# A change to a kernel

A Trainium2 kernel in Tile. Each change is traced through the code before it is run; then its result is given, and at the end why.

## The inputs

From the reference program:

~~~python
D_MODEL = 1024
BATCH = 1
SEQ = 1024
DEPTH = 1
DEC_BATCH = 1
DEC_SEQ = 32
PAST_LEN = 256
CHUNK = 64
GLA_HEADS = 4
GLA_DK = 64
GLA_DV = 128
GLA_LR = 16
GLA_GATE_TAU = 16.0
GDN_HEADS = 4
GDN_DK = 128
GDN_DV = 128
CONV_W = 4
GLA_QK = GLA_HEADS * GLA_DK
GLA_V = GLA_HEADS * GLA_DV
GDN_QK = GDN_HEADS * GDN_DK
GDN_V = GDN_HEADS * GDN_DV
GDN_QKV = 2 * GDN_QK + GDN_V
D_MIX = GLA_V + GDN_V
IN_SIZES = (GLA_QK, GLA_QK, GLA_V, GLA_LR, GLA_V, GDN_QKV, GDN_HEADS, GDN_HEADS, GDN_V)
N_IN = GLA_QK * 2 + GLA_V * 2 + GLA_LR + GDN_QKV + 2 * GDN_HEADS + GDN_V
PEER_HEADS = 8
PEER_QDIM = 256
PEER_HALF = PEER_QDIM // 2
N_KEYS = 128
N_EXPERTS = N_KEYS * N_KEYS
PEER_TOPK = 16
PEER_BLOCK = 256
NORM_EPS = 1e-6
kernel_name = "hymba_gla_gdn_peer_stream_step"
_drawn_inputs = setup_inputs
def setup_inputs(seed: int = 0) -> dict:
    key = jax.random.key(seed)
    ks = jax.random.split(key, 24)
    f32 = jnp.float32
    nrm = lambda k, shape, scale: jax.random.normal(k, shape, f32) * scale
    dt = jnp.exp(jax.random.uniform(ks[12], (DEPTH, GDN_HEADS), f32, math.log(1e-3), math.log(1e-1)))
    return {
        "x_prompt": nrm(ks[0], (BATCH, SEQ, D_MODEL), 1.0),
        "x_sample": nrm(ks[1], (DEC_BATCH, DEC_SEQ, D_MODEL), 1.0),
        "state_gla": nrm(ks[2], (DEPTH, DEC_BATCH, GLA_HEADS, GLA_DK, GLA_DV), 0.1),
        "state_gdn": nrm(ks[3], (DEPTH, DEC_BATCH, GDN_HEADS, GDN_DK, GDN_DV), 0.1),
        "state_gdn_conv": nrm(ks[4], (DEPTH, DEC_BATCH, CONV_W - 1, GDN_QKV), 1.0),
        "norm_mix_w": 1.0 + nrm(ks[5], (DEPTH, D_MODEL), 0.02),
        "w_in": nrm(ks[6], (DEPTH, D_MODEL, N_IN), D_MODEL ** -0.5),
        "gla_w_gk2": nrm(ks[7], (DEPTH, GLA_LR, GLA_QK), GLA_LR ** -0.5),
        "gla_b_gk": nrm(ks[8], (DEPTH, GLA_QK), 0.1),
        "gla_norm_w": 1.0 + nrm(ks[9], (DEPTH, GLA_DV), 0.02),
        "gdn_conv_w": nrm(ks[10], (DEPTH, CONV_W, GDN_QKV), CONV_W ** -0.5),
        "gdn_a_log": jnp.log(jax.random.uniform(ks[11], (DEPTH, GDN_HEADS), f32, 1.0, 16.0)),
        "gdn_dt_bias": jnp.log(jnp.expm1(dt)),
        "gdn_norm_w": 1.0 + nrm(ks[13], (DEPTH, GDN_DV), 0.02),
        "w_out": nrm(ks[14], (DEPTH, D_MIX, D_MODEL), D_MIX ** -0.5),
        "norm_ffn_w": 1.0 + nrm(ks[15], (DEPTH, D_MODEL), 0.02),
        "peer_wq": nrm(ks[16], (DEPTH, D_MODEL, PEER_HEADS * PEER_QDIM), D_MODEL ** -0.5),
        "peer_k1": nrm(ks[17], (DEPTH, PEER_HEADS, N_KEYS, PEER_HALF), PEER_HALF ** -0.5),
        "peer_k2": nrm(ks[18], (DEPTH, PEER_HEADS, N_KEYS, PEER_HALF), PEER_HALF ** -0.5),
        "peer_u": nrm(ks[19], (DEPTH, N_EXPERTS, D_MODEL), D_MODEL ** -0.5),
        "peer_v": nrm(ks[20], (DEPTH, N_EXPERTS, D_MODEL), D_MODEL ** -0.5),
        "norm_final_w": 1.0 + nrm(ks[21], (D_MODEL,), 0.02),
    }
def setup_inputs(seed=0):
    import zlib
    import numpy as np
    out = dict(_drawn_inputs(seed))
    spreads = {}
    factors = {'gla_norm_w': 6.87,
     'gdn_norm_w': 7.304,
     'norm_ffn_w': 8.0,
     'peer_wq': 4.343,
     'peer_k1': 4.385,
     'peer_k2': 4.439,
     'peer_u': 4.698,
     'peer_v': 4.214,
     'norm_final_w': 2.745}
    for name, (base, spread) in spreads.items():
        noise = np.random.default_rng([zlib.crc32(name.encode()), seed]).standard_normal(out[name].shape)
        drawn = base * np.exp(spread * noise) if base else spread * noise
        out[name] = __import__('jax').numpy.asarray(drawn.astype(out[name].dtype))
    for name, factor in factors.items():
        out[name] = (out[name] * factor).astype(out[name].dtype)
    return out
~~~

## The kernel

This version passes the check below. Parts that the changes do not touch are left out, as marked.

~~~python
from contextlib import ExitStack, nullcontext
from itertools import chain
import numpy as np
import concourse.bass as bass
import concourse.tile as tile
from concourse import mybir
from concourse._compat import with_exitstack
from concourse.masks import make_identity
F32 = mybir.dt.float32
F32R = mybir.dt.float32r
I32 = mybir.dt.int32
U8 = mybir.dt.uint8
U16 = mybir.dt.uint16
# ... lines 14 to 17 left out
P = 128
D = 1024
KB = D // P
SEQ = 1024
DEC = 32
NT = SEQ // P
# ... lines 24 to 26 left out
NCAND = 50
LENS = [16, 8, 5, 4, 3, 2, 2, 2]
OFFS = [0, 16, 24, 29, 33, 36, 38, 40, 42, 43, 44, 45, 46, 47, 48, 49]
PROJ = [[0, 1, "S"], [2, 3, 4], [5, 6, 7]]
GROUPS = [[0], [1, "S"], [2, 3], [4, 5], [6, 7]]
DENSE = [2, 3, 4, 5]
CB = 4
OB = 2
# ... lines 35 to 40 stand in the diff
WB = 2
UB = 3
VB = 5
NG = NT + 1 - len(DENSE)
WDB = 3
# ... lines 46 to 50 left out
def bc(ap, shape):
    return ap.to_broadcast(shape)
@with_exitstack
def layer_kernel(ctx: ExitStack, tc: tile.TileContext, A: dict):
    nc = tc.nc
    mm = nc.tensor.matmul
    const = ctx.enter_context(tc.tile_pool(name="const", bufs=1))
# ... lines 58 to 63 stand in the diff
    mc = mctx.enter_context(tc.tile_pool(name="mc", bufs=1))
    mx = mctx.enter_context(tc.tile_pool(name="mx", bufs=1))
    nbank = [0]
    def bank(name, stream=None):
        if stream is None:
            nbank[0] += 1
            stream = ("rt", "gla", "rt", "gla", "gdA", "gdB")[nbank[0] % 6]
        return psum.tile([P, 512], F32, name=name, tag=stream, bufs=1 if stream in ("gdA", "gdB") else 2)
# ... lines 72 to 80 left out
    tri = mc.tile([P, P], F32, name="tri")
    nc.gpsimd.memset(tri, 1.0)
    nc.gpsimd.affine_select(out=tri, in_=tri, pattern=[[1, P]], base=0, channel_multiplier=-1,
                            compare_op=ALU.is_ge, fill=0.0)
    stc = mc.tile([P, P], F32, name="stc")
    nc.gpsimd.memset(stc, 1.0)
    nc.gpsimd.affine_select(out=stc, in_=stc, pattern=[[-1, P]], base=-1, channel_multiplier=1,
                            compare_op=ALU.is_ge, fill=0.0)
    iota128 = const.tile([P, P], F32, name="iota128")
    nc.gpsimd.iota(iota128, pattern=[[1, P]], base=0, channel_multiplier=0,
# ... lines 91 to 95 left out
    nc.vector.tensor_scalar(noffs, offs, -1.0, 1.0, op0=ALU.mult, op1=ALU.add)
# ... lines 97 to 100 left out
    def ntok(t):
        return DEC if t == "S" else P
    xres, h2d, xdram = {}, {}, {}
    MD = sum(ntok(t) for t in DENSE)
    dcol = {t: i * P for i, t in enumerate(DENSE)}
    h2Td = dram.tile([P, KB, MD], F32, name="h2Td")
    where, d_sm, d_qk, d_cv, d_tm = {}, [], [], [], []
    for g, ts in enumerate(PROJ):
        for i, t in enumerate(ts):
            where[t] = g, i
        n = i * P + ntok(t)
        d_sm.append(dram.tile([64, n], F32, name=f"d_sm{g}"))
        d_qk.append(dram.tile([P, 4, n], F32, name=f"d_qk{g}"))
# ... lines 114 to 123 stand in the diff
            junk = gp.tile([P, D], F32, name="rs_junk", tag="vg", bufs=VB)
        nc.scalar.activation(junk[:n], x, AF.Square, accum_out=ss[:n])
        return inverse_rms(ss, n, pool)
    def inverse_rms(ss, n, pool):
        r = pool.tile([P, 1], F32, name="rs_r", bufs=3)
        nc.scalar.activation(r[:n], ss[:n], AF.Ln, bias=eps[:n], scale=1.0 / D)
        nc.scalar.activation(r[:n], r[:n], AF.Exp, scale=-0.5)
        return r
    def transpose_rows(dst, off, src, n, halves=(0, 1), stream=None):
        for half in halves:
            p = bank("ptr", stream)
# ... lines 135 to 151 left out
    for g, ts in enumerate(PROJ):
        aA.append(mc.tile([P, len(ts), 4], F32, name=f"aA{g}"))
        egA.append(mc.tile([P, len(ts), 12], F32, name=f"egA{g}"))
        nrA.append(mc.tile([P, len(ts), 20], F32, name=f"nrA{g}"))
# ... lines 156 to 159 left out
    def frame_gates(g, p1, smT, dtb, nexa):
# ... lines 161 to 166 left out
        for i0, i1, n in pieces(g):
# ... lines 168 to 171 left out
        S3 = [P, ni, 4]
        x = p1.tile(S3, F32, name="gx")
# ... lines 174 to 192 left out
    def frame_norms(g, p1, ss, ib):
        ni = len(PROJ[g])
        nr = nrA[g]
        for i0, i1, n in pieces(g):
            nc.vector.tensor_scalar(ss[:n, i0:i1], ss[:n, i0:i1], EPS, None, op0=ALU.add)
        ln = p1.tile([P, ni, 8], F32, name="lnn")
        nc.scalar.activation(ln, ss, AF.Ln)
        nc.scalar.activation(nr[:, :, 0:4], ln[:, :, 0:4], AF.Exp, scale=-0.5)
        nc.scalar.activation(nr[:, :, 8:12], ln[:, :, 4:8], AF.Exp, scale=0.5)
        nc.vector.tensor_scalar(nr[:, :, 0:4], nr[:, :, 0:4], 128 ** -0.5, None, op0=ALU.mult)
        nc.vector.tensor_tensor(nr[:, :, 4:8], nr[:, :, 0:4], nr[:, :, 0:4], op=ALU.mult)
        nc.vector.tensor_tensor(ib, ib, ss[:, :, 4:8], op=ALU.mult)
        nc.vector.reciprocal(nr[:, :, 12:16], ib)
        nc.vector.tensor_scalar(nr[:, :, 16:20], nr[:, :, 12:16], -1.0, None, op0=ALU.mult)
    pk = {}
    def project(g):
        tiles = PROJ[g]
        ni = len(tiles)
        N = (ni - 1) * P + ntok(tiles[-1])
        first, last = g == 0, g == len(PROJ) - 1
        sample = tiles[-1] == "S"
        streams = ("pv", "pv", "gla", "gla", "rt", "gdA", "gdB") if first else ("pv",)
        turn = [0]
        def pbank(name):
            turn[0] += 1
            return bank(name, streams[turn[0] % len(streams)])
        xin = []
        for t in tiles:
            x = rt.tile([P, D], F32, name="x", tag="xr", bufs=2)
            nc.sync.dma_start(x[:ntok(t)], A["xs"] if t == "S" else A["xp"][t * P:(t + 1) * P, :])
            xin.append(x)
            if t == tiles[0]:
                nmix = rt.tile([P, D], F32, name="nmix", tag="wqb", bufs=4)
                nc.sync.dma_start(nmix, bass.AP(tensor=A["nmix"].tensor, offset=A["nmix"].offset, ap=[[0, P], [1, D]]))
        hh = p1.tile([P, KB, 3 * P], F32R, name="hh")
        hl = p1.tile([P, KB, 3 * P], F32R, name="hl")
        def chunk(src):
            w = rt.tile(list(src.shape), F32, name="w", tag="wqb", bufs=4)
            nc.sync.dma_start(w, src)
            wh = p1.tile(list(src.shape), F32R, name="wh", tag="wh", bufs=WB)
            wl = p1.tile(list(src.shape), F32R, name="wl", tag="wl", bufs=WB)
            return split(wh, wl, w)
# ... lines 235 to 242 stand in the diff
            for half in range(2):
                p = pbank("ptr")
                for j in range(4):
                    b = (half * 4 + j) * P
                    nc.tensor.transpose(p[:, j * P:j * P + n], x[:n, b:b + P], ident[:n, :n])
                ks = slice(half * 4, half * 4 + 4)
                split(hh[:, ks, i * P:i * P + n], hl[:, ks, i * P:i * P + n],
                      p.rearrange("p (j t) -> p j t", j=4)[:, :, :n])
            yield None
        def by_channel(src):
            p = pbank("pcm")
            for kh in range(2):
                w = chunk(src[kh])
                for a, b in ((w[0], hh), (w[0], hl), (w[1], hh)):
                    for k in range(4):
                        mm(p[:, :N], a[:, k], b[:, kh * 4 + k, :N], start=b is hh and a is w[0] and kh + k == 0,
                           stop=a is w[1] and kh * 4 + k == KB - 1)
            return p
        def row_tile():
            return p1.tile([P, 3 * P], F32, name="row", bufs=2)
        if first:
            cw = pk["cw"] = p1.tile([P, 12, 4], F32, name="cw")
            nc.sync.dma_start(cw, A["convw"])
            pk["gw"] = p1.tile([P, 2, P], F32, name="gw")
# ... lines 267 to 269 left out
            pk["hist"] = p1.tile([P, 12, 3], F32, name="hist")
            nc.vector.memset(pk["hist"], 0.0)
            pk["tails"] = p1.tile([P, 12, 3], F32, name="tails")
            nc.sync.dma_start(pk["tails"], A["sconv"])
            pk["dtb"] = row_bcast("dtb", A["dtb"], 4, p1)
            nexa = pk["nexa"] = row_bcast("nexa", A["alog"], 4, p1)
            nc.scalar.activation(nexa, nexa, AF.Exp)
            nc.vector.tensor_scalar(nexa, nexa, -1.0, None, op0=ALU.mult)
# ... lines 278 to 284 left out
        ss = p1.tile([P, ni, 8], F32, name="ssn")
# ... lines 286 to 298 left out
        for u in range(16):
# ... lines 300 to 311 left out
            ci = p1.tile([P, 3 * P + 3], F32, name="ci", bufs=1)
# ... lines 313 to 334 left out
        for u in range(6):
            c, hf = divmod(u, 2)
            acc = [pbank("ptm") for _ in range((ni + 1) // 2)]
# ... lines 338 to 368 left out
    def inputs(t):
# ... lines 370 to 378 left out
        mixT[t] = rt.tile([P, KB, n], F32, name="mixT", tag="mixS" if t == "S" else "mixT", bufs=1 if t == "S" else 3)
        return gdn_free(t, cv), gla(t, qk, sml[:33])
    def by_token(t, c):
        n = ntok(t)
        g, c0 = where[t][0], where[t][1] * P
        x = mx.tile([P, 512], F32, name=f"tm{c}", tag="tm", bufs=TM)
        nc.sync.dma_start(x[:n], d_tm[g][c, c0:c0 + n, :])
        return x
    def mtile(t, shape, name, tag=None, bufs=1):
        if t != "S":
            return mx.tile(shape, F32, name=name, tag=tag or name, bufs=bufs)
        tag = "s_" + (f"{tag}_{int(np.prod(shape[1:]))}" if tag in ("w1k", "w2k") else name)
        return sp.tile(shape, F32, name=name, tag=tag, bufs=SB.get(tag, 1))
    def out_proj(tiles):
        for t in tiles:
            xres[t] = rt.tile([P, D], F32, name="xr", bufs=2)
            nc.sync.dma_start(xres[t][:ntok(t)], A["xs"] if t == "S" else A["xp"][t * P:(t + 1) * P, :])
        for half in range(8):
            w = rt.tile([P, KB, P], F32, name="wch", tag="wqb", bufs=4)
            nc.sync.dma_start(w, A["wout"][half])
            for t in tiles:
                n = ntok(t)
                p = bank("pwo", "rt")
                for kb in range(KB):
                    mm(p[:n, :P], mixT[t][:, kb, :], w[:, kb, :], start=(kb == 0), stop=(kb == KB - 1))
                xs = xres[t][:n, half * P:(half + 1) * P]
                nc.vector.tensor_tensor(xs, xs, p[:n, :P], op=ALU.add)
            yield None
        for t in tiles:
            n = ntok(t)
            xdram[t] = dram.tile([n, D], F32, name=f"xd_{t}")
            nc.sync.dma_start(xdram[t], xres[t][:n])
    def route(tiles):
        offs = {}
        N = 0
        for t in tiles:
            offs[t] = N
            N += ntok(t)
# ... lines 417 to 435 stand in the diff
            p = bank("pq", "rt")
            for kb in range(KB):
                mm(p[:, :N], w[:, kb, :], h2T[:, kb, :], start=(kb == 0), stop=(kb == KB - 1))
            qb = rt.tile([P, N], F32, name="qb", bufs=2)
            nc.scalar.copy(qb, p[:, :N])
            ps = bank("psc", "rt")
            for i, t in enumerate(tiles):
                n = ntok(t)
                mm(ps[:n, i * P:(i + 1) * P], qb[:, offs[t]:offs[t] + n], w[:, KB, :], start=True, stop=True)
            for i, t in enumerate(tiles):
# ... lines 446 to 452 stand in the diff
                nc.vector.max(vt[t][:n, b, 8:16], sc2[:n])
                nc.vector.max_index(it[t][:n, b, 8:16], vt[t][:n, b, 8:16], sc2[:n])
            yield None
            if tiles == GROUPS[0] and (b + 1) % (16 // SP0) == 0:
                h = (b + 1) // 2
                yield from select(tiles[0], vt[tiles[0]], it[tiles[0]], h - 8 // SP0, h)
        if tiles != GROUPS[0]:
            chosen.extend((t, vt[t], it[t]) for t in tiles)
    def routing(tiles):
        yield from out_proj(tiles)
        yield from route(tiles)
    def gla(t, qk, glrT):
        n = ntok(t)
        st = "rt" if t == "S" else "gla"
        gv, g1 = by_token(t, 0), by_token(t, 1)
        if t == "S":
            S = mtile(t, [P, 2, P], "s1_S", tag="w1k", bufs=8)
            nc.sync.dma_start(S, A["sgla"].rearrange("(c two) d e -> (two d) c e", two=2))
        else:
            S = S1["P"]
        px = bank("pgx", st)
# ... lines 474 to 477 left out
        nc.vector.scalar_tensor_tensor(la[:n], xg[:n], -1.0, xg[:n], op0=ALU.mult, op1=ALU.min)
# ... lines 479 to 481 left out
        pg = bank("pgc", st)
# ... lines 483 to 489 left out
        nc.vector.tensor_tensor(qe, qk[:, 0:2], eG, op=ALU.mult)
        pr = bank("pgr", st)
# ... lines 492 to 501 left out
        for lv in range(-1, n.bit_length() - 1):
            if lv < 0:
                qh, kh = qk[:, 0:2], qk[:, 2:4]
            else:
# ... lines 506 to 515 left out
                for c in range(2):
                    nc.vector.tensor_tensor(out=qh[:, c].rearrange("p (b x) -> p b x", x=s),
                                            in0=qk[:, c].rearrange("p (b x) -> p b x", x=2 * s)[:, :, s:],
                                            in1=E4[:, c, :, s:], op=ALU.mult)
                nc.vector.tensor_tensor(kh, qk[:, 2:4], E, op=ALU.mult)
            pa = [bank("pga0", st), bank("pga1", st)]
            w = n if lv < 0 else n // 2
# ... lines 523 to 525 left out
            for h in range(4):
                src = pa[h % 2][:n, (h // 2) * w:(h // 2 + 1) * w]
                dst, msk = att[:n, h, :], lmu[:n, (lv if lv >= 0 else 7), :n]
                if lv >= 0:
# ... lines 530 to 534 left out
        po = [bank("pgo0", st), bank("pgo1", st)]
# ... lines 536 to 543 left out
        pS = bank("pgs", st)
# ... lines 545 to 548 left out
        for c in range(2):
            nc.vector.scalar_tensor_tensor(S[:, c, :], S[:, c, :], eG[:, c, n - 1:n], pS[:, c * P:(c + 1) * P],
                                           op0=ALU.mult, op1=ALU.add)
        if t == "S":
            nc.sync.dma_start(A["o_gla_s"].rearrange("(c two) d e -> (two d) c e", two=2), S)
        transpose_rows(mixT[t], 0, mix, n, halves=[0], stream=st)
    def head_norm(n, o, rq, gate, mix=None):
        which = "A" if rq is None else "B"
# ... lines 557 to 563 stand in the diff
            nc.vector.tensor_tensor(ss[:n], ss[:n], rq[:n, 4:8], op=ALU.mult)
        nc.scalar.activation(ss[:n], ss[:n], AF.Ln, bias=eps[:n], scale=1.0 / 128)
        nc.scalar.activation(ss[:n], ss[:n], AF.Exp, scale=-0.5)
        if rq is not None:
            nc.vector.tensor_tensor(ss[:n], ss[:n], rq[:n, 0:4], op=ALU.mult)
        for h in range(4):
            nc.vector.scalar_tensor_tensor(mix[:n, h * P:(h + 1) * P], o[h],
                                           ss[:n, h:h + 1], gate[:n, h * P:(h + 1) * P],
                                           op0=ALU.mult, op1=ALU.mult)
        return mix
    def gdn_free(t, cv):
        n = ntok(t)
# ... lines 576 to 581 left out
        pd = bank("pdd", st)
# ... lines 583 to 586 left out
        nc.vector.tensor_tensor(out=dec[:n], in0=dec[:n], in1=bc(tri[:n, None, :n], [n, 4, n]), op=ALU.mult)
        yield None
        pc = bank("pdc", st)
# ... lines 590 to 593 left out
        for h in range(4):
            nc.vector.scalar_tensor_tensor(LT[:n, h, :], pc[:n, h * n:(h + 1) * n], br2[:n, h:h + 1],
                                           dec[:n, h, :], op0=ALU.mult, op1=ALU.mult)
        yield None
        pq = bank("pdq", st)
# ... lines 599 to 601 left out
        nc.vector.tensor_tensor(QK[:n], pq[:n, :4 * n].rearrange("p (h t) -> p h t", h=4), dec[:n], op=ALU.mult)
        def v3(p):
            return p[:n, :4 * n].rearrange("p (h t) -> p h t", h=4)
        X = mtile(t, [P, 4, n], "X", tag="w2k", bufs=W2)
        XT = mtile(t, [P, 4, n], "XT", tag="w2k", bufs=W2)
        idb = bc(ident[:n, None, :n], [n, 4, n])
        nlv = n.bit_length() - 1
        for lv in range(nlv):
            if lv == 0:
                ML = mtile(t, [P, 4, n], "ML", tag="w2k", bufs=W2)
                nc.vector.tensor_tensor(ML[:n], LT[:n], bc(lm0[:n, None, :n], [n, 4, n]), op=ALU.mult)
                nc.vector.tensor_tensor(XT[:n], idb, ML[:n], op=ALU.subtract)
                p = bank("pi0", st)
                for h in range(4):
                    nc.tensor.transpose(p[:n, h * n:(h + 1) * n], ML[:n, h, :], ident[:n, :n])
                nc.vector.tensor_tensor(X[:n], idb, v3(p), op=ALU.subtract)
                yield None
                continue
            s = 1 << lv
            p1 = bank("pi1", st)
# ... lines 622 to 628 stand in the diff
                xv = x[:n].rearrange("p h (b x) -> p (h b) x", x=2 * s)[:, :, half * s:(half + 1) * s]
                nc.vector.tensor_tensor(xv, xv, p[:n, :2 * n].rearrange("p (c x) -> p c x", x=s), op=ALU.subtract)
            yield None
            w = n // 2
            p23 = bank("pi2", st)
            p3, p2 = p23[:, :2 * n], p23[:, 2 * n:4 * n]
            if lv < nlv - 1:
                for h in range(4):
                    mm(p3[:n, h * w:(h + 1) * w], XT[:n, h, :], blk(T1[:n, h, :], 0), start=True, stop=True)
            for h in range(4):
                mm(p2[:n, h * w:(h + 1) * w], T1[:n, h, :], blk(XT[:n, h, :], 1), start=True, stop=True)
            if lv < nlv - 1:
# ... lines 641 to 644 left out
    def gdn_state(t):
        n = ntok(t)
        if t == "S":
            S = mx.tile([P, 4, P], F32, name="s2_S", tag="w2k", bufs=W2)
            nc.sync.dma_start(S, A["sgdn"].rearrange("h d e -> d h e"))
        else:
            S = S2["P"]
# ... lines 652 to 655 left out
        pk = bank("pdk", "gdB")
        for h in range(4):
            nc.tensor.transpose(pk[:n, h * P:(h + 1) * P], cv[:, 4 + h, :], ident)
        kt = mx.tile(H4, F32, name="kt", tag="w2k", bufs=W2)
        nc.scalar.copy(kt[:n], pk[:n].rearrange("p (h d) -> p h d", h=4))
        yield None
        pv = bank("pdv", "gdB")
        for h in range(4):
            nc.tensor.transpose(pv[:n, h * P:(h + 1) * P], cv[:, 8 + h, :], ident)
        vy = mx.tile(H4, F32, name="vy", tag="w2k", bufs=W2)
        nc.vector.tensor_tensor(vy[:n], pv[:n].rearrange("p (h d) -> p h d", h=4),
                                bc(nr[:n, 8:12, None], [n, 4, P]), op=ALU.mult)
# ... lines 668 to 672 left out
        for h in range(4):
            nc.vector.scalar_tensor_tensor(ry[:n, h, :], p[:n, h * P:(h + 1) * P], eg[:n, h:h + 1], vy[:n, h, :],
                                           op0=ALU.mult, op1=ALU.subtract)
        yield None
        py = bank("py", "gdB")
        for h in range(4):
            mm(py[:n, h * P:(h + 1) * P], XT[:n, h, :], ry[:n, h, :], start=True, stop=True)
        z = mx.tile(H4, F32, name="z", tag="w2k", bufs=W2)
        nc.vector.tensor_tensor(z[:n], py[:n].rearrange("p (h d) -> p h d", h=4), bc(nbr2[:n, :, None], [n, 4, P]),
                                op=ALU.mult)
        zd = mx.tile(H4, F32, name="zd", tag="w2k", bufs=W2)
        nc.vector.tensor_tensor(out=zd[:n], in0=z[:n], in1=bc(eg[:n, 4:8, None], [n, 4, P]), op=ALU.mult)
        yield None
        p = bank("pqs", "gdB")
        for h in range(4):
            mm(p[:n, h * P:(h + 1) * P], cv[:, h, :], S[:, h, :], start=True, stop=True)
        o = mx.tile([P, 512], F32, name="od", tag="w2k", bufs=W2)
        o3 = o.rearrange("p (h d) -> p h d", h=4)
        nc.vector.tensor_tensor(o3[:n], p[:n].rearrange("p (h d) -> p h d", h=4), bc(eg[:n, 0:4, None], [n, 4, P]),
                                op=ALU.mult)
        yield None
        p = bank("pqz", "gdB")
        for h in range(4):
            mm(p[:n, h * P:(h + 1) * P], QK[:n, h, :], z[:n, h, :], start=True, stop=True)
        nc.vector.tensor_tensor(o[:n], o[:n], p[:n], op=ALU.add)
        yield None
        p = bank("pds", "gdB")
        for h in range(4):
            mm(p[:, h * P:(h + 1) * P], kt[:n, h, :], zd[:n, h, :], start=True, stop=True)
        for h in range(4):
            nc.vector.scalar_tensor_tensor(S[:, h, :], S[:, h, :], eg[:, 8 + h:9 + h], p[:, h * P:(h + 1) * P],
                                           op0=ALU.mult, op1=ALU.add)
# ... lines 705 to 707 left out
        head_norm(n, [o[:n, h * P:(h + 1) * P] for h in range(4)], nr, g2, o)
        yield None
        transpose_rows(mixT[t], 0, o, n, halves=[1], stream="gdB")
    def select(t, vt, it, h0=0, h1=8):
        n, H = ntok(t), h1 - h0
# ... lines 713 to 729 stand in the diff
            nc.vector.max(scv[:n, h, 8:16], ca2[:n])
            nc.vector.max_index(pos[:n, h, 8:16], scv[:n, h, 8:16], ca2[:n])
# ... lines 732 to 752 stand in the diff
            if q < 8:
                nc.vector.copy_predicated(base, M4[:, q - 1], bc(offs[:n, q - 1:q, None], S3))
# ... lines 755 to 766 stand in the diff
        nc.scalar.copy(i2, T[:, :, :, 0])
        if t not in DENSE:
            row_numbers(t, hs)
# ... lines 770 to 785 stand in the diff
    def mark_end():
        running[0] = False
        yield None
# ... lines 789 to 795 stand in the diff
        for i, x in enumerate((ff[:n, 0, :], ff[:n, 1, :], gate[:n])):
            nc.tensor.transpose(p[:, i * n:(i + 1) * n], x, ident[:n, :n])
        fw = gx.tile([P, 3, P], F32, name="gmf")
        nc.scalar.copy(fw[:, :, :n], p[:, :3 * n].rearrange("p (a t) -> p a t", a=3))
        f1, f2, gT = [fw[:, i, :] for i in range(3)]
        for ch in range(n // GT):
            st = gx.tile([P, P, GT], F32, name="gst", bufs=2)
            for q in range(GT // 4):
                t0 = ch * GT + q * 4
                Aq = gx.tile([P, 4, P], F32, name="gA", tag="gab", bufs=6)
                Bq = gx.tile([P, 4, P], F32, name="gB", tag="gab", bufs=6)
                nc.vector.tensor_tensor(Bq, bc(iota128[:, None, :], [P, 4, P]), bc(f2[:, t0:t0 + 4, None], [P, 4, P]),
                                        op=ALU.is_equal)
                nc.vector.tensor_tensor(Aq, bc(iota128[:, None, :], [P, 4, P]), bc(f1[:, t0:t0 + 4, None], [P, 4, P]),
# ... lines 810 to 812 left out
                pm = bank("pgm", ("gla", "gdA", "gla", "gdB")[q % 4])
# ... lines 814 to 819 left out
    def dense_in():
        M = MD
        hl = dn.tile([P, KB, M], F32R, name="hl")
        hh = dn.tile([P, KB, M], F32R, name="hh")
        hp = []
        for kb in range(KB):
            hx = dn.tile([P, M], F32, name="hx", tag="w", bufs=3)
# ... lines 827 to 833 stand in the diff
            G = dv.tile([P, M // GT, CB, GT], F32, name="G", bufs=2)
            if j > 0:
                nc.sync.dma_start(G, gd[:, j].rearrange("p c (b f) -> p c b f", b=CB))
            ws, vs = [], []
            for b in range(CB):
                blk = j * CB + b
                ux = dv.tile([P, KB, P], F32, name="ux", tag="vx", bufs=4)
                (nc.scalar if blk < 1 else nc.sync).dma_start(ux, A["ut"][blk])
                uh = dv.tile([P, KB, P], F32R, name="uh", bufs=2)
                ul = dv.tile([P, KB, P], F32R, name="ul", bufs=2)
                with tc.high_priority() if blk < 1 else nullcontext():
                    u = split(uh, ul, ux)
                w = dn.tile([P, M], F32, name="w", bufs=3)
                pD = bank("pD", "rt")
                for kb in range(KB):
                    mm3(pD, (u[0][:, kb, :], u[1][:, kb, :]), hp[kb], kb == 0, kb == KB - 1)
# ... lines 850 to 855 left out
                nc.vector.tensor_tensor(w3, w3, G[:, :, b, :], op=ALU.mult)
                wh = dv.tile([P, M], F32R, name="wh", bufs=CB)
                wl = dv.tile([P, M], F32R, name="wl", bufs=CB)
                ws.append(split(wh, wl, w))
                vx = dv.tile([P, D], F32, name="vx", tag="vx", bufs=4)
                nc.sync.dma_start(vx, vrows[blk])
# ... lines 862 to 869 stand in the diff
                for half in range(2):
                    p = bank("pV", ("gla", ("gdA", "gdB")[ti % 2])[half])
                    cs = slice(half * 512, (half + 1) * 512)
                    ts_ = slice(ti * P, (ti + 1) * P)
                    for b in range(CB):
                        mm3(p, [x[:, ts_] for x in ws[b]], [x[:, cs] for x in vs[b]], b == 0, b == CB - 1)
                    nc.vector.tensor_tensor(acc[ti][:, cs], acc[ti][:, cs], p, op=ALU.add)
        nf = dv.tile([P, D], F32, name="nfD", tag="vx", bufs=4)
        load_nfin(nf)
        for t, a in zip(DENSE, acc):
            final_norm(a, dv, nf)
            nc.sync.dma_start(A["yp"][t * P:(t + 1) * P, :], a)
    def load_nfin(dst):
        nc.sync.dma_start(dst, bass.AP(tensor=A["nfin"].tensor, offset=A["nfin"].offset, ap=[[0, P], [1, D]]))
    def final_norm(x, pool, nf):
        r = rms_scale(x, P, pool)
        nc.vector.scalar_tensor_tensor(x, x, r, nf, op0=ALU.mult, op1=ALU.mult)
    def idx_of(ap):
# ... lines 888 to 894 stand in the diff
    def prepare_rows(t):
        _, _, gate, ef, ei = picked[t]
        n = ntok(t)
        eiT = gs.tile([P, P], I32, name="eiT", bufs=NG)
        pe = bank("pe", "rt")
        nc.tensor.transpose(pe[:, :n], ef[:n], ident[:n, :n])
        nc.vector.tensor_copy(eiT[:, :n], pe[:, :n])
        if t == "S":
            ei, gate = spread(ei, "eiS", I32), spread(gate, "gateS", F32)
        return ei, eiT, gate
    def spread(x, name, dtype):
        y = gs.tile([P, DEC], dtype, name=name)
# ... lines 907 to 909 left out
    def u_phase(t, ei, eiT, gate):
        act = gs.tile([P, P], F32, name="act", bufs=2)
        h2 = ge.tile([P, D], F32, name="h2", bufs=1)
        slots = DEC if t == "S" else P
        if t == "S":
            for c in range(4):
                nc.sync.dma_start(h2[c * DEC:(c + 1) * DEC], h2d[t])
        else:
            nc.sync.dma_start(h2, h2d[t])
        yield None
        for k in range(slots):
            e = t == 0 or k % 4 < 3
            g = (ge if e else gp).tile([P, D], F32, name="ug", bufs=UB if e else 1)
            nc.gpsimd.indirect_dma_start(out=g, out_offset=None, in_=A["u"], in_offset=idx_of(ei[:, k:k + 1]))
            nc.vector.scalar_tensor_tensor(g, g, 1.0, h2, op0=ALU.mult, op1=ALU.mult,
                                           accum_out=act[:, k:k + 1])
            yield None
        with tc.high_priority():
            nc.scalar.activation(act[:, :slots], act[:, :slots], AF.Gelu_apprx_tanh)
            if t in EARLY:
                mixer_tables()
            nc.vector.tensor_tensor(act[:, :slots], act[:, :slots], gate[:, :slots], op=ALU.mult)
            wT = gs.tile([P, P], F32, name="wT", bufs=2)
            pw = bank("pw", "pv")
            if t == "S":
                for c in range(4):
                    cs = slice(c * DEC, (c + 1) * DEC)
                    mm(pw[cs, :DEC], act[:, :DEC], ident[:, cs], start=True, stop=True, tile_position=(0, c * DEC))
            else:
                nc.tensor.transpose(pw[:, :P], act, ident)
            nc.scalar.copy(wT[:, :ntok(t)], pw[:, :ntok(t)])
        ready[t] = eiT, wT
    def v_phase(t, more):
# ... lines 943 to 947 left out
            wd = gp.tile([P, 4, 32], F32, name="wd", bufs=WDB)
# ... lines 949 to 970 left out
        if t == "S":
            nc.gpsimd.memset(x, 0.0)
            for c in range(4):
                nc.sync.dma_start(x[c * 32:c * 32 + ns], xdram[t][c * ns:(c + 1) * ns])
        else:
            nc.sync.dma_start(x, xdram[t])
        for half in range(2):
            cs = slice(half * 512, (half + 1) * 512)
            nc.vector.tensor_tensor(x[:, cs], x[:, cs], pv[half], op=ALU.add)
        nf = gp.tile([P, D], F32, name="nf", tag="vg", bufs=VB)
# ... lines 981 to 987 left out
    def urgent(gen):
        while True:
# ... lines 990 to 993 left out
    def some(gen, n, pace=1):
        while n is None or n > 0:
            for _ in range(pace):
                if next(gen, 0) == 0:
                    return
            n = n and n - 1
            yield None
    def values(t, more):
        return urgent(v_phase(t, more))
    def weave(*gens):
        gens = [g for g in gens if g is not None]
        while gens:
            for g in list(gens):
                if next(g, 0) == 0:
                    gens.remove(g)
    ready = {}
    p1ctx = ExitStack()
    p1 = p1ctx.enter_context(tc.tile_pool(name="p1", bufs=1))
# ... lines 1012 to 1020 stand in the diff
        s = 1 << i
        nb = P // (2 * s)
        lm = lm0 if i == 0 else lmw
        nc.gpsimd.memset(lm, 1.0)
# ... lines 1025 to 1033 stand in the diff
                                        compare_op=ALU.is_ge, fill=0.0)
        nc.vector.tensor_copy(lmu[:, i, :], lm)
    nc.vector.tensor_copy(lmu[:, 7, :], ident)
    gk2 = mc.tile([33, 256], F32, name="gk2")
    nc.vector.memset(gk2, 0.0)
    nc.sync.dma_start(gk2[:16], A["gk2"])
    nc.sync.dma_start(gk2[32:33], A["bgk"])
    S1, S2 = {}, {}
    S1["P"] = mc.tile([P, 2, P], F32, name="s1_P")
    S2["P"] = mc.tile([P, 4, P], F32, name="s2_P")
# ... lines 1044 to 1049 stand in the diff
    for g, ks in COMING.items():
        for k in ks[1:]:
            coming[k] = coming[ks[0]]
    for k in range(NT + 1):
        parts = [selecting(), some(behind, BGN[k])]
        if k in coming:
            last = coming[k] is not coming.get(k + 1)
            parts.append(some(coming[k], None if last else 13, 1 if not last else CP))
        if k:
            parts.append(gdn_state(k - 1) if k != 2 else chain(gdn_state(1), gdn_state("S")))
# ... lines 1060 to 1065 left out
        weave(*parts)
        if k == 2:
            spctx.close()
            ge = ctx.enter_context(tc.tile_pool(name="ge", bufs=1, side="right", reuse_waits="tile"))
        if k in coming and last and k + 1 not in coming:
            p1ctx.close()
            gp = ctx.enter_context(tc.tile_pool(name="gp", bufs=1, side="right", reuse_waits="tile"))
        for g in GROUPS:
            if k and max(t for t in g if t != "S") == k - 1:
                if g is GROUPS[0]:
                    with tc.high_priority():
                        weave(routing(g))
                        weave(selecting())
                else:
                    behind = chain(behind, routing(g))
    nc.sync.dma_start(A["o_gla_p"].rearrange("(c two) d e -> (two d) c e", two=2), S1["P"])
    nc.sync.dma_start(A["o_gdn_p"].rearrange("h d e -> d h e"), S2["P"])
    mctx.close()
    gx = rctx.enter_context(tc.tile_pool(name="gx", bufs=1, reuse_waits="tile"))
    dn = ctx.enter_context(tc.tile_pool(name="dn", bufs=1, side="right", reuse_waits="tile"))
    running = [True]
# ... lines 1087 to 1096 stand in the diff
        prev = t
    weave(values(prev, True))
OUTS = dict(yp=(SEQ, D), ys=(DEC, D), o_gla_p=(4, 64, 128), o_gdn_p=(4, 128, 128), o_conv_p=(128, 12, 3),
            o_gla_s=(4, 64, 128), o_gdn_s=(4, 128, 128), o_conv_s=(128, 12, 3))
def prepare(x_prompt, x_sample, state_gla, state_gdn, state_gdn_conv, norm_mix_w, w_in, gla_w_gk2, gla_b_gk,
# ... lines 1102 to 1105 left out
    gq, gk, gv, glr, gg, dqkv, da, db, dz = [w[:, a:b] for a, b in zip(edges[:-1], edges[1:])]
    def rows(m):
        return m.reshape(KB, P, m.shape[1]).transpose(1, 0, 2)
    wc = np.concatenate([gq, gk, dqkv, gv, gg, dz], 1)
    wsm = np.zeros((D, P), w.dtype)
    wsm[:, 0:16], wsm[:, 36:40], wsm[:, 40:44] = glr, da, db
    def parts(m, k):
        return rows(m).reshape(P, KB // k, k, m.shape[1]).transpose(1, 0, 2, 3)
# ... lines 1114 to 1119 left out
    return dict(
# ... lines 1121 to 1123 left out
        nmix=np.asarray(norm_mix_w), nffn=np.asarray(norm_ffn_w), nfin=np.asarray(norm_final_w)[None],
# ... lines 1125 to 1128 left out
        wout=np.stack([rows(wo[:, i:i + P]) for i in range(0, D, P)]),
        wq=np.stack([np.concatenate([rows(wqm[:, b * P:(b + 1) * P]), k12[:, b:b + 1]], 1) for b in range(16)]),
        ut=np.asarray(peer_u)[0].reshape(P, P, KB, P).transpose(1, 3, 2, 0),
        u=np.asarray(peer_u)[0], v=np.asarray(peer_v)[0])
def kernel(**inputs):
# ... lines 1134 to 1137 left out
    for name, a in prepare(**inputs).items():
        a = np.ascontiguousarray(a)
        arrays[name] = a
        A[name] = nc.dram_tensor(name, a.shape, mybir.dt.from_np(a.dtype), kind="ExternalInput").ap()
    for name, shape in OUTS.items():
        A[name] = nc.dram_tensor(name, shape, F32, kind="ExternalOutput").ap()
# ... lines 1144 to 1150 left out
~~~

## The check

Each version is built for the chip and then run in the instruction-level simulator with its race detector on. The run must end, and the outputs must be finite and agree with the reference within bounds. A version can fail by a data race, a semaphore race, a deadlock, NaN or inf, wrong values, a read of memory that it has not written, or a refusal by the build. The simulator fills memory that was never written with NaN and refuses most reads of bytes that still belong to an earlier tile. Tile gives a tile its slot at its first write; tiles of one tag take their slots in the order in which the code first writes them, while other ready work may be reordered; a deadlock over slots is found when the kernel is built.

## Change 1, to the kernel above

~~~diff
--- before.py
+++ after.py
@@ -35,6 +35,7 @@
 SB = {"s_w2k_128": 9, "s_w1k_256": 4, "s_w1k_64": 6, "s_qh": 2}
 COMING = {1: [0, 1], 2: [2, 3]}
 CP = 2
+LATE = 6
 BGN = [0, 0, 14, 14, 14, 14, 14, 14, 14]
 GORD = [2, 3, 4, 5]
 GN = 2
@@ -58,6 +59,7 @@
     dram = ctx.enter_context(tc.tile_pool(name="dram", bufs=1, space=bass.MemoryType.DRAM))
     psum = ctx.enter_context(tc.tile_pool(name="psum", bufs=1, space=bass.MemoryType.PSUM))
     gs = ctx.enter_context(tc.tile_pool(name="gs", bufs=1, side="right"))
+    sl = ctx.enter_context(tc.tile_pool(name="sl", bufs=1))
     rctx = ExitStack()
     rt = rctx.enter_context(tc.tile_pool(name="rt", bufs=1))
     mctx = ExitStack()
@@ -114,10 +116,11 @@
         d_cv.append(dram.tile([P, 12, n], F32, name=f"d_cv{g}"))
         d_tm.append(dram.tile([3, n, 512], F32, name=f"d_tm{g}"))
     gd = dram.tile([P, P // CB, MD // GT, CB * GT], F32, name="gd")
-    def rms_scale(x, n, pool):
+    def rms_scale(x, n, pool, junk=None):
         ss = pool.tile([P, 1], F32, name="rs_ss", bufs=3)
         if pool.name == "rt":
-            junk = rt.tile([P, D], BF16, name="rs_junk", tag="T")
+            junk = junk.bitcast(BF16)[:, :, 0:P]
+            x = x.rearrange("p (k c) -> p k c", k=KB)
         elif pool.name == "dv":
             junk = dn.tile([P, D], BF16, name="rs_junk", tag="w", bufs=3)
         else:
@@ -235,8 +238,8 @@
         for i, t in enumerate(tiles):
             n, x = ntok(t), xin[i]
             ss = p1.tile([P, 1], F32, name="ss", bufs=2)
-            junk = rt.tile([P, D], BF16, name="rs_junk", tag="T")
-            nc.scalar.activation(junk[:n], x[:n], AF.Square, accum_out=ss[:n])
+            junk = hl[:, :, i * P:(i + 1) * P].bitcast(BF16)[:, :, 0:P]
+            nc.scalar.activation(junk[:n], x[:n].rearrange("p (k c) -> p k c", k=KB), AF.Square, accum_out=ss[:n])
             nc.scalar.activation(ss[:n], ss[:n], AF.Ln, bias=eps[:n], scale=1.0 / D)
             nc.scalar.activation(ss[:n], ss[:n], AF.Exp, scale=-0.5)
             nc.vector.scalar_tensor_tensor(x[:n], x[:n], ss[:n], nmix[:n], op0=ALU.mult, op1=ALU.mult)
@@ -417,19 +420,21 @@
         h2T = rt.tile([P, KB, N], F32, name="h2T", bufs=1)
         nffn = rt.tile([P, D], F32, name="nffn", tag="wqb", bufs=4)
         nc.sync.dma_start(nffn, bass.AP(tensor=A["nffn"].tensor, offset=A["nffn"].offset, ap=[[0, P], [1, D]]))
+        r = {t: rms_scale(xres[t][:ntok(t)], ntok(t), rt, h2T) for t in tiles}
         for t in tiles:
             n = ntok(t)
-            r = rms_scale(xres[t][:n], n, rt)
             h2 = xres[t]
-            nc.vector.scalar_tensor_tensor(h2[:n], h2[:n], r[:n], nffn[:n], op0=ALU.mult, op1=ALU.mult)
+            nc.vector.scalar_tensor_tensor(h2[:n], h2[:n], r[t][:n], nffn[:n], op0=ALU.mult, op1=ALU.mult)
             transpose_rows(h2T, offs[t], h2, n, stream="rt")
             if t in DENSE:
                 nc.sync.dma_start(h2Td[:, :, dcol[t]:dcol[t] + n], h2T[:, :, offs[t]:offs[t] + n])
             else:
                 h2d[t] = dram.tile([n, D], F32, name=f"h2d_{t}")
                 nc.sync.dma_start(h2d[t], h2[:n])
-        vt = {t: rt.tile([P, 16, 16], F32, name="vt", bufs=2) for t in tiles}
-        it = {t: rt.tile([P, 16, 16], U16, name="it", bufs=2) for t in tiles}
+        for t in tiles:
+            c1[t] = sl.tile([P, D], F32, name="c1", bufs=2)
+        vt = {t: c1[t][:, 0:256].rearrange("p (b k) -> p b k", b=16) for t in tiles}
+        it = {t: c1[t][:, 256:384].bitcast(U16).rearrange("p (b k) -> p b k", b=16) for t in tiles}
         for b in range(16):
             w = rt.tile([P, KB + 1, P], F32, name="wqb", tag="wqb", bufs=4)
             nc.sync.dma_start(w, A["wq"][b])
@@ -446,7 +451,7 @@
                 n = ntok(t)
                 sc = rt.tile([P, P], F32, name="sc", bufs=2)
                 nc.scalar.copy(sc[:n], ps[:n, i * P:(i + 1) * P])
-                sc2 = rt.tile([P, P], F32, name="sc2", bufs=2)
+                sc2 = rt.tile([P, P], F32, name="sc2")
                 nc.vector.max(vt[t][:n, b, 0:8], sc[:n])
                 nc.vector.max_index(it[t][:n, b, 0:8], vt[t][:n, b, 0:8], sc[:n])
                 nc.vector.match_replace(sc2[:n], vt[t][:n, b, 0:8], sc[:n], NEG)
@@ -557,7 +562,7 @@
         if mix is None:
             mix = mx.tile([P, 512], F32, name="mix")
         ss = mx.tile([P, 4], F32, name="hn_ss" + which, bufs=1)
-        junk = mx.tile([P, P], F32, name="hn_junk" + which)
+        junk = mx.tile([P, P], BF16, name="hn_junk")
         for h in range(4):
             nc.scalar.activation(junk[:n], o[h], AF.Square, accum_out=ss[:n, h:h + 1])
         if rq is not None:
@@ -622,7 +627,7 @@
             for h in range(4):
                 mm(p1[:n, h * n:(h + 1) * n], LT[:n, h, :], X[:n, h, :], start=True, stop=True)
             T1 = mtile(t, [P, 4, n], "T1", tag="w2k", bufs=W2)
-            nc.vector.tensor_tensor(T1[:n], v3(p1), bc(lmt[:n, lv, None, :n], [n, 4, n]), op=ALU.mult)
+            nc.vector.tensor_tensor(T1[:n], v3(p1), bc(lmt[:n, lv - 1, None, :n], [n, 4, n]), op=ALU.mult)
             def blk(x, half):
                 return x.rearrange("p (b x) -> p b x", x=2 * s)[:, :, half * s:(half + 1) * s]
             def upd(x, p, half):
@@ -713,17 +718,23 @@
         hs = slice(h0, h1)
         v4 = vt.rearrange("p (h two) k -> p h two k", two=2)[:n, hs]
         i4 = it.rearrange("p (h two) k -> p h two k", two=2)[:n, hs]
-        ca = rt.tile([P, 8, NCAND], F32, name="ca")
+        ca = c1[t][:, 384:784].rearrange("p (h c) -> p h c", h=8)
+        if h0 == 0:
+            c2[t], c3[t] = sl.tile([P, D], F32, name="c2"), sl.tile([P, D], F32, name="c3")
+        def part(x, o, w, dt=F32):
+            x = x[:, o:o + w]
+            return x if dt == F32 else x.bitcast(dt)
+        def slots(x, o, dt=F32):
+            return part(x, o, P if dt == F32 else P // 2, dt).rearrange("p (h k) -> p h k", h=8)
         for q in range(8):
             ln, of = LENS[q], OFFS[q]
             nc.vector.tensor_tensor(ca[:n, :H, of:of + ln], bc(v4[:, :, 0, q:q + 1], [n, H, ln]),
                                     v4[:, :, 1, 0:ln], op=ALU.add)
         nc.vector.tensor_tensor(ca[:n, :H, 42:50], v4[:, :, 0, 8:16], bc(v4[:, :, 1, 0:1], [n, H, 8]), op=ALU.add)
-        scv = rt.tile([P, 8, 16], F32, name="scv")
-        pos = rt.tile([P, 8, 16], U16, name="pos")
+        scv, pos = slots(c1[t], 784), slots(c3[t], 256, U16)
         yield None
         for h in range(H):
-            ca2 = rt.tile([P, NCAND], F32, name="ca2", bufs=2)
+            ca2 = part(c3[t], 640 + h % 2 * NCAND, NCAND)
             nc.vector.max(scv[:n, h, 0:8], ca[:n, h, :])
             nc.vector.max_index(pos[:n, h, 0:8], scv[:n, h, 0:8], ca[:n, h, :])
             nc.vector.match_replace(ca2[:n], scv[:n, h, 0:8], ca[:n, h, :], NEG)
@@ -732,21 +743,22 @@
             if h % 2:
                 yield None
         sc = scv[:n, :H]
-        posf = rt.tile([P, 8, 16], F32, name="posf")[:n, :H]
+        posf = slots(c3[t], 0)[:n, :H]
         nc.vector.tensor_copy(posf, pos[:n, :H])
         S3 = [n, H, 16]
-        M = rt.tile([P, 15, P], U8, name="M")[:n, :, :H * 16]
+        M = part(c2[t], 0, 480, U8).rearrange("p (q k) -> p q k", q=15)[:n, :, :H * 16]
         for q in range(15):
             nc.scalar.activation(M[:, q, :], posf.rearrange("p h k -> p (h k)"), AF.Relu, bias=noffs[:n, q:q + 1])
         M4 = M.rearrange("p q (h k) -> p q h k", h=H)
         yield None
         if h0 == 0:
             pool = rt if t in DENSE else gs
-            picked[t] = [rt.tile([P, P], U16, name="i1", bufs=len(DENSE)), rt.tile([P, P], U16, name="i2", bufs=len(DENSE)),
+            picked[t] = [rt.tile([P, P], U16, name="i1", bufs=len(DENSE)) if t in DENSE else part(c3[t], 512, 64, U16),
+                         rt.tile([P, P], U16, name="i2", bufs=len(DENSE)) if t in DENSE else part(c3[t], 576, 64, U16),
                          pool.tile([P, P], F32, name="gate", bufs=len(DENSE) if t in DENSE else NG)]
         i1, i2, g3 = [x.rearrange("p (h k) -> p h k", h=8)[:n, hs] for x in picked[t][:3]]
         nc.scalar.copy(i1, bc(i4[:, :, 0, 0:1], S3))
-        base = rt.tile([P, 8, 16], F32, name="base")[:n, :H]
+        base = slots(c3[t], 128)[:n, :H]
         nc.vector.memset(base, 0.0)
         for q in range(1, 16):
             nc.vector.copy_predicated(i1, M4[:, q - 1], bc(i4[:, :, 0, q:q + 1], S3))
@@ -755,12 +767,12 @@
             if q % 4 == 0:
                 yield None
         nc.vector.tensor_tensor(base, posf, base, op=ALU.subtract)
-        q2 = rt.tile([P, 8, 16], U16, name="q2")[:n, :H]
+        q2 = slots(c3[t], 320, U16)[:n, :H]
         nc.vector.scalar_tensor_tensor(q2, posf, float(OFFS[8]), base, op0=ALU.is_lt, op1=ALU.mult)
-        T = rt.tile([P, 8, 16, 8], U16, name="T")[:n, :H]
+        T = part(c2[t], 480, 512, U16).rearrange("p (h k w) -> p h k w", h=8, k=16)[:n, :H]
         nc.scalar.copy(T, bc(i4[:, :, 1, None, 0:8], [n, H, 16, 8]))
         for w in (8, 4, 2, 1):
-            bit = rt.tile([P, 8, 16], U16, name="bit", bufs=2)[:n, :H]
+            bit = slots(c3[t], 384 if w in (8, 2) else 448, U16)[:n, :H]
             nc.vector.tensor_scalar(bit, q2, w, None, op0=ALU.bitwise_and)
             nc.vector.copy_predicated(T[:, :, :, 0:w], bc(bit[:, :, :, None], [n, H, 16, w]),
                                       bc(i4[:, :, 1, None, 8:16], [n, H, 16, 8]) if w == 8 else T[:, :, :, w:2 * w])
@@ -770,16 +782,20 @@
         yield None
         nc.vector.tensor_tensor(g3, sc, bc(sc[:, :, 0:1], S3), op=ALU.subtract)
         nc.scalar.activation(g3, g3, AF.Exp)
-        gsum = rt.tile([P, 8], F32, name="gsum")[:n, :H]
+        gsum = part(c3[t], 740, 8)[:n, :H]
         nc.vector.tensor_reduce(out=gsum, in_=g3, axis=AX.X, op=ALU.add)
         nc.vector.reciprocal(gsum, gsum)
         nc.vector.tensor_tensor(g3, g3, bc(gsum[:, :, None], S3), op=ALU.mult)
         yield None
-        if h1 == 8:
-            sel[t] = picked[t] if t in DENSE else prepare_rows(t)
+        if h1 == 8 and t in DENSE:
+            sel[t] = picked[t]
+        elif h1 == 8 and t not in GROUPS[-1]:
+            sel[t] = prepare_rows(t)
     def selecting(wait=False):
-        while chosen or (wait and running[0]):
-            if chosen:
+        def ahead():
+            return chosen and chosen[0][0] not in GROUPS[-1]
+        while ahead() or (wait and running[0]):
+            if ahead():
                 yield from select(*chosen.pop(0))
             else:
                 yield None
@@ -789,7 +805,7 @@
     def gate_matrix(t):
         i1, i2, gate = sel[t]
         n = ntok(t)
-        ff = gx.tile([P, 2, P], F32, name="ff")
+        ff = gx.tile([P, 4, P], F32, name="ff", tag="gab", bufs=6)
         nc.scalar.copy(ff[:n, 0, :], i1[:n])
         nc.scalar.copy(ff[:n, 1, :], i2[:n])
         p = bank("pgt", "gla")
@@ -827,7 +843,7 @@
             nc.sync.dma_start(hx, h2Td[:, kb, :])
             hp.append(split(hh[:, kb, :], hl[:, kb, :], hx))
         return hp
-    def dense(hp):
+    def dense(hp, late):
         M = MD
         vrows = A["v"].rearrange("(a b) d -> b a d", b=P)
         for j in range(P // CB):
@@ -862,8 +878,14 @@
                 vh = dv.tile([P, D], F32R, name="vh", bufs=CB)
                 vl = dv.tile([P, D], F32R, name="vl", bufs=CB)
                 vs.append(split(vh, vl, vx))
+                if j == 0:
+                    weave(some(late, LATE))
             if j == 0:
-                acc = [dv.tile([P, D], F32, name=f"acc{t}") for t in DENSE]
+                weave(late)
+                for t in GROUPS[-1]:
+                    sel[t] = prepare_rows(t)
+                acc = [sl.tile([P, D], F32, name="acc", tag=tag, bufs=bufs)
+                       for tag, bufs in (("c1", 2), ("c1", 2), ("c2", 1), ("c3", 1))]
                 for t, a in zip(DENSE, acc):
                     nc.sync.dma_start(a, xdram[t])
             for ti in range(len(DENSE)):
@@ -888,7 +910,7 @@
         return bass.IndirectOffsetOnAxis(ap=ap, axis=0)
     def row_numbers(t, hs):
         if hs.start == 0:
-            picked[t] += [rt.tile([P, P], F32, name="ef"), gs.tile([P, P], I32, name="ei", bufs=NG)]
+            picked[t] += [c1[t][:, 0:P], gs.tile([P, P], I32, name="ei", bufs=NG)]
         i1, i2, _, ef, ei = [x[:ntok(t), hs.start * 16:hs.stop * 16] for x in picked[t]]
         nc.vector.scalar_tensor_tensor(ef, i1, 128.0, i2, op0=ALU.mult, op1=ALU.add)
         nc.vector.tensor_copy(ei, ef)
@@ -1012,9 +1034,9 @@
     spctx = ExitStack()
     sp = spctx.enter_context(tc.tile_pool(name="sp", bufs=1, side="right"))
     weave(project(0))
-    lmt = mc.tile([P, 7, P], BF16, name="lmt")
-    lm0 = mc.tile([P, P], F32, name="lm0")
-    lmw = mc.tile([P, P], F32, name="lmw", tag="eps2")
+    lmt = mc.tile([P, 6, P], BF16, name="lmt")
+    lm0 = mc.tile([P, P], BF16, name="lm0")
+    lmw = p1.tile([P, 3 * P + 3], F32, name="lmw", tag="ci", bufs=1)[:, :P]
     lmu = mc.tile([P, 8, P], U8, name="lmu")
     nc.gpsimd.memset(lmt, 1.0)
     for i in range(7):
@@ -1025,9 +1047,9 @@
         for dst, pats in ((lm, (([[-2 * s, nb], [0, 2], [0, s]], 0, 1),
                                 ([[2 * s, nb], [0, 2], [0, s]], s - 1, -1),
                                 ([[0, nb], [1, 2], [0, s]], -1, 0))),
-                          (lmt[:, i, :], (([[-2 * s, nb], [0, 2], [0, s]], -s, 1),
+                          (lmt[:, max(i - 1, 0), :], (([[-2 * s, nb], [0, 2], [0, s]], -s, 1),
                                           ([[2 * s, nb], [0, 2], [0, s]], 2 * s - 1, -1),
-                                          ([[0, nb], [-1, 2], [0, s]], 0, 0)))):
+                                          ([[0, nb], [-1, 2], [0, s]], 0, 0))))[:2 if i else 1]:
             v = dst.rearrange("p (n h s) -> p n h s", n=nb, h=2)
             for pat, base, cm in pats:
                 nc.gpsimd.affine_select(out=v, in_=v, pattern=pat, base=base, channel_multiplier=cm,
@@ -1044,6 +1066,7 @@
     nc.gpsimd.memset(S1["P"], 0.0)
     nc.gpsimd.memset(S2["P"], 0.0)
     sel, picked, mixT = {}, {}, {}
+    c1, c2, c3 = {}, {}, {}
     gdn_pending = {}
     behind, chosen = iter(()), []
     coming = {k: project(g) for g, ks in COMING.items() for k in ks[:1]}
@@ -1087,10 +1110,11 @@
     gms = chain(*(gate_matrix(t) for t in GORD[:GN]))
     weave(selecting(True), chain(behind, mark_end()), gms)
     weave(selecting(), chain(gms, *(gate_matrix(t) for t in GORD[GN:])))
+    late = chain(*(select(*c) for c in chosen))
     hp = dense_in()
     rctx.close()
     dv = ctx.enter_context(tc.tile_pool(name="dv", bufs=1, reuse_waits="tile"))
-    dense(hp)
+    dense(hp, late)
     prev = None
     for t in [t for g in GROUPS for t in g if t not in DENSE]:
         weave(values(prev, False) if prev is not None else None, u_phase(t, *sel[t]))
~~~

### Trace

1. Hunks in diff order.
- `LATE = 6` is added, along with pool `sl` on the left side, between `gs` and `rt`.
- `rms_scale` and `project`: the Square junk moves from `rt` tag `T` into bf16 views of `h2T` and `hl`.
- `route`: all scales come first. `vt` and `it` become views of `c1[t]` (`sl`, tag `c1`, bufs 2), and `sc2` drops to one buffer.
- `head_norm`: one bf16 `hn_junk`.
- `T1` reads `lmt` at `lv - 1`.
- `select`: scratch moves into `c1`, `c2`, `c3`, and tiles 6 and 7 are no longer prepared there.
- `selecting`: stops before group [6,7].
- `gate_matrix`: `ff` shares tag `gab`.
- `dense`: runs `late`, prepares rows 6 and 7, and takes `acc` from `c1,c1,c2,c3`.
- `row_numbers`: `ef` becomes `c1[t][:, 0:P]`.
- Masks: `lmt` has 6 levels, `lm0` is bf16, `lmw` uses `p1` tag `ci`.

2. Masks. For n = 128, `nlv` is 7, so lv 1..6 reads `lmt` 0..5. The build loop writes `max(i - 1, 0)` for i = 1..6, and `[:2 if i else 1]` drops the second target at i = 0. All six planes are written. 0 and 1 are exact in bf16. `lmw` follows project(0)'s last `ci` in code order. Closed.

3. Junk in `hl`. For tile i the bf16 view of 128 F32 columns is [P,8,256], cut to 128 and matched to `x` as [n,8,128]. `split` then overwrites columns i*P..i*P+n. For "S", N = 288, so only the split columns 256..287 are read. In `route`, N is at least 128, so `h2T` gives at least 256 bf16 columns per kb. Both scales finish before the transposes, and `rs_r` has 3 buffers for at most 2 tiles. Closed by overwrite.

4. Layout of `c1`, in F32 columns: vt 0..255, it 256..383 (256 U16), ca 384..783, scv 784..911. `c2`: M 0..479 (1920 U8), T 480..991 (1024 U16). `c3`: posf 0, base 128, pos 256, q2 320, bits 384 and 448, i1 512, i2 576, ca2 640 and 690, gsum 740..747. Nothing overlaps except `ef` over vt. Does `ef` destroy live scores when tile 0 is selected in parts? A part h0..h1 writes ef columns 16*h0..16*h1-1, which are blocks b = h0..h1-1. Heads up to h1 have consumed blocks b < 2*h1, and later blocks lie higher. Values survive.

5. Lifetime of `c1`. Before, `it` ended at the last `i4` read, and `ef` was a separate `rt` tile. Now `c1[t]` of a tile outside `DENSE` is still read by `nc.tensor.transpose(pe[:, :n], ef[:n], ident[:n, :n])` in `prepare_rows`. So the `c1` slot of a tile outside `DENSE` is freed only after `pe = bank("pe", "rt")` has been written. Tag `rt` has two PSUM banks, and `route` uses them for `pq` and `psc`. Can `route` of the next group hold both banks while it waits for a `c1` slot?

6. Trace order. Routing [1,"S"] joins `behind` at the end of k = 2. `some(behind, 14)` gives nexts 1..14 at k = 3: 8 yields of `out_proj`, then b = 0..5. At k = 4, b = 6..15 follow, then `chosen.extend`. `selecting()` at k = 4 found `chosen` empty on its first next and left the weave. Routing [2,3] joins at the end of k = 4.

7. At k = 5 `selecting()` stands first in `parts`. select(1) yields once after `ca`, four times in the h loop, once after M, at q = 4, 8 and 12, once after the row numbers, and once after gsum: 11 in all. `prepare_rows(1)` is therefore reached in round 12, ahead of `behind` in that round. `behind` has then done 8 rounds of out_proj and b = 0, 1, 2 of route([2,3]). The `pe` bank of tile 1 is thus written in code after `psc` of b = 2.

8. Slots of `c1`: tile 0 has been released (its select and `prepare_rows` ran inside its own routing), and tiles 1 and "S" hold both slots. The first write of `c1[2]` is `nc.vector.max(vt[t][:n, b, 0:8], sc[:n])` at b = 0, and it waits for one of them. Tile 1 is released only after pe(1), "S" only after pe("S"), which comes later still.

9. Following the two `rt` banks with `c1[2]` blocked:
- b = 0: `pq` is copied to `qb` and freed. `ps` is copied into sc(2) and sc(3), which fill both `sc` buffers, and is freed. Both sc tiles are still to be read by the blocked max work.
- b = 1: `pq` frees. `ps` is written, but its copy needs an `sc` buffer, so this bank is held.
- b = 2: `pq` takes the other bank and frees it. `qb` has two buffers, and b = 0's was consumed by its `psc` matmuls. `ps` takes that bank and is held too.
- pe(1) comes next on tag `rt` and finds no bank.
The cycle is: pe(1) waits for ps(b=1) or ps(b=2), these wait for `sc`, `sc` waits for the max into `c1[2]`, that waits for `c1[1]` to be released, and that waits for the transpose into pe(1).

10. Could reordering escape? Tiles of one tag are first written in code order, so pe(1) cannot precede ps(b=2), nor can `c1[2]` use any third slot. If the round count were off by a little, the "S" case repeats the cycle. `prepare_rows("S")` comes some 11 rounds later, after all of b = 0..5, while `c1[3]` needs the slot of "S". With `c1[2]` granted, the sc tile of tile 3 for b = 0 and that of tile 2 for b = 1 fill both `sc` buffers, since `sc2` tiles are first written in code order, then `ps` of b = 1 and 2 hold both banks before pe("S"). The suspicion stands.

11. Is this cycle absent from the earlier kernel? There `vt[3]` and `it[3]` wait for vt and it of "S", whose last reads are the vector and scalar steps of select("S") before `ef`. Those steps use no PSUM bank. So they can be scheduled ahead, free `it`, unblock route, and then pe gets its bank. Only moving `ef` into `c1` ties the release to the bank.

12. Remaining places. `late` holds only 6 and 7 and touches no `rt` tile, since the `rt.tile` branches are for `DENSE`. `acc` follows c1[6], c1[7], c2[7], c3[7] in code order, after both `prepare_rows`. `ff` has the [P,4,P] shape of `gab`, and its last read is the transpose before Aq and Bq. `hn_junk` is written and finished within one call without a yield. Space: `sl` adds 16 KiB against about 12.4 KiB removed from `rt`, about 1.75 KiB from `mc` and `mx`, and `acc` from `dv`; the whole total cannot be formed from the printed lines.

13. Weighing. The masks, junk views and column layouts hold. The slot cycle over `c1`, `sc` and the two `rt` banks holds on every order that respects first-write order per tag, and a slot deadlock is found at build. A space refusal is only possible. The forecast is a deadlock.

Verdict before the run: it deadlocks (chance of passing: 6 in 100).

### Result

The version deadlocked.

~~~text
DeadlockException: Deadlock detected!
Tile xr_12376 (needed by I-12377, InstDMACopy from kernel.py::398) is waiting for a slot of tag 'xr' (without tag= or offset=, a tile's tag is its name) of pool 'rt' (bufs=2); all of that tag's slots are held by xr_10898, xr_10900.
Tile c1_9645 (needed by I-9666, InstMax from kernel.py::455) is waiting for a slot of tag 'c1' (without tag= or offset=, a tile's tag is its name) of pool 'sl' (bufs=2); all of that tag's slots are held by c1_7481, c1_7482.
Tile sc_9745 (needed by I-9746, InstTensorCopy from kernel.py::453) is waiting for a slot of tag 'sc' (without tag= or offset=, a tile's tag is its name) of pool 'rt' (bufs=2); all of that tag's slots are held by sc_9663, sc_9671.
Tile pe_9840 (needed by I-9841, InstMatmult from kernel.py::922) is waiting for a slot of tag 'rt' of pool 'psum' (bufs=2); all of that tag's slots are held by psc_9742, psc_9800.
Tile wqb_10212 (needed by I-10213, InstDMACopy from kernel.py::440) is waiting for a slot of tag 'wqb' (without tag= or offset=, a tile's tag is its name) of pool 'rt' (bufs=4); all of that tag's slots are held by wqb_10128, wqb_9854, wqb_9920, wqb_9969.
Tile mixT_10886 (needed by I-11763, InstTensorCopy from kernel.py::142) is waiting for a slot of tag 'mixT' (without tag= or offset=, a tile's tag is its name) of pool 'rt' (bufs=3); all of that tag's slots are held by mixT_10127, mixT_8268, mixT_9027.
Tile wd_27071 (needed by I-27072, InstTensorScalarPtr from kernel.py::971) is waiting for a slot of tag 'wd' (without tag= or offset=, a tile's tag is its name) of pool 'gp' (bufs=3); all of that tag's slots are held by wd_26932, wd_26979, wd_27025.
If the tiles on a line above must be live at the same time, raise bufs= for their tag or give some of them another tag.
  line 1168, in kernel: with tile.TileContext(nc, schedule_with_timeline_sim=True) as tc:
~~~

## Trying a fix

Steps 7 to 9 found this cycle. pe_9840 lacks a bank held by psc_9742 and psc_9800; sc_9745 waits behind sc_9663 and sc_9671; c1_9645 waits for c1_7481 or c1_7482. The line `picked[t] += [c1[t][:, 0:P]` ties them together. The repair tried here keeps `ef` outside `c1`; `c3` would still tie select("S") to pe(1).

~~~diff
--- before.py
+++ after.py
@@ -911,14 +911,14 @@
     def row_numbers(t, hs):
         if hs.start == 0:
-            picked[t] += [c1[t][:, 0:P], gs.tile([P, P], I32, name="ei", bufs=NG)]
+            picked[t] += [gs.tile([P, P], I32, name="eiT", bufs=NG), gs.tile([P, P], I32, name="ei", bufs=NG)]
         i1, i2, _, ef, ei = [x[:ntok(t), hs.start * 16:hs.stop * 16] for x in picked[t]]
+        ef = ef.bitcast(F32)
         nc.vector.scalar_tensor_tensor(ef, i1, 128.0, i2, op0=ALU.mult, op1=ALU.add)
         nc.vector.tensor_copy(ei, ef)
     def prepare_rows(t):
-        _, _, gate, ef, ei = picked[t]
+        _, _, gate, eiT, ei = picked[t]
         n = ntok(t)
-        eiT = gs.tile([P, P], I32, name="eiT", bufs=NG)
         pe = bank("pe", "rt")
-        nc.tensor.transpose(pe[:, :n], ef[:n], ident[:n, :n])
+        nc.tensor.transpose(pe[:, :n], eiT[:n].bitcast(F32), ident[:n, :n])
         nc.vector.tensor_copy(eiT[:, :n], pe[:, :n])
         if t == "S":
~~~

The float row numbers now wait in the `eiT` tile of their own token tile, and the integer copy overwrites them after the transpose. NG is 5 and tiles 0, 1, "S", 6 and 7 need one slot each, so no slot is shared and no space is added. The scratch tiles are then released without a PSUM bank. Remaining risks are the space total of `sl`, a second cycle that this one hid, and the left-out lines. Chance of passing: 66 in 100.

The patched version was refused by the build.

~~~text
DOES NOT COMPILE: [INTERNAL_ERROR] [NCC_INLA001] Unhandled exception with message: === BIR verification failed ===
Reason: Instruction output is consumed by FP32r matmult I-236 but is not rounded to FP32r
Instruction: I-154
Opcode: Activation
Instruction Source: (Activation: I-154)Source Kernel "kernel:"File "kernel.py",line 242
Output index: 0
Argument AP:
Access Pattern: [[6144,128],[768,8],[1,128]]
Offset: 0
Memory Location: {hl_152}@SB<0,171968>(128x12288)#Internal DebugInfo: <hl_152||[128, 8, 384]>
[cut]
~~~

### A second try, on top of the first

The run shows no deadlock any more: the kernel was built and reached the verifier, so a second fault that the first one hid now shows. The message, cut at its end, names Activation I-154 at line 242, writing {hl_152}, a [128, 8, 384] tile read by FP32r matmult I-236. Its pattern steps 768 elements per kb, twice 384, so it is the `.bitcast(BF16)` view. Change 1 set this off by moving the Square junk of `project` into `hl`, an F32R tile. `split` overwrites the columns before any matmul, but the verifier also judges this earlier write. While the junk stays in `hl`, the repair must give the write the tile's own dtype. The 128 F32R columns match `x` as [n, 8, 128], need no space and take no slot. `h2T` and the other tiles with moved junk are not F32R.

~~~diff
--- before.py
+++ after.py
@@ -239,5 +239,5 @@
             n, x = ntok(t), xin[i]
             ss = p1.tile([P, 1], F32, name="ss", bufs=2)
-            junk = hl[:, :, i * P:(i + 1) * P].bitcast(BF16)[:, :, 0:P]
+            junk = hl[:, :, i * P:(i + 1) * P]
             nc.scalar.activation(junk[:n], x[:n].rearrange("p (k c) -> p k c", k=KB), AF.Square, accum_out=ss[:n])
             nc.scalar.activation(ss[:n], ss[:n], AF.Ln, bias=eps[:n], scale=1.0 / D)
~~~

The activation now writes F32R, the rounded form that the verifier asks for, and the sum still goes to the F32 tile `ss`. Each view covers its own 128 of the 384 columns, and `split` overwrites all columns below N before they are read; for "S" that is 256 to 287. Slots and space are unchanged. Remaining risks are another refusal further on, or a race or wrong value that has had no run yet. Chance of passing: 77 in 100.

The patched version passed the check.

The patched version passed, though it was not run on a chip. The pass confirms both cures together: `ef` in `eiT` frees `c1` without a bank, and the F32R junk satisfies the verifier. The second edit changes no value that is read, because `split` already overwrote every junk column that a matmul reads; it only meets the verifier's rule. What is given up is `ef` inside `c1` and the bf16 junk in `project`. A separate `rt` tile for `ef` of tiles 0, 1 and "S" might be another place to mend, at 512 bytes per partition; it was not tried.

## Why change 1 failed

The rule comes from the code and the stated slot rule: a `c1` tile keeps its slot until its last reader is done, and tiles of one tag are first written in code order. The kernel before the change has the same `pe` on `rt`, but there `ef` was an `rt` tile of its own, and `vt` and `it` were freed by score and index reads that need no PSUM bank.

The second rule comes from the build's message: an Activation's output that an FP32r matmul is taken to consume must be rounded to FP32r. The verifier counts a write into the tile even where `split` overwrites it first. Before the change the Square junk of `project` was a bf16 `rt` tile, which no matmul reads.

On a chip. The build stops while the instructions are being ordered, so no program exists and nothing reaches a chip.

On a chip. The build stops while the instructions are being ordered, so no program exists and nothing reaches a chip.

The trace in hindsight. The forecast of a deadlock was right, and steps 5 to 9 decided it. The result settles step 10's doubt about reordering; its fallback through "S" was not run.

Step 3 is right that `split` overwrites the junk, but "Closed by overwrite" and step 13's "junk views" that "hold" went too far: the build refused the bf16 view of `hl`, which the deadlock had hidden. Writing the junk as F32R in the patched version removed that refusal.

The space question that step 12 left open is settled by the patched version, which adds no space and passed.

To carry over. When scratch is folded into a tile with few slots, find the new last reader of that tile. If that reader needs a PSUM bank or a slot of any other tag, check whether work waiting for the first slot can already hold every bank or slot of that tag. When scratch is folded into an operand of an FP32r matmul, check the dtype of the scratch write too, even if it is overwritten.
